# A change to a kernel

A Trainium2 kernel in raw Bass. Each change is traced through the code before it is run; then its result is given, and at the end why.

## The inputs

From the reference program:

~~~python
D_MODEL = 1024
BATCH = 1
SEQ = 512
DEPTH = 1
CHUNK = 64
QBLOCK = 128
PEER_BLOCK = 128
D_MIX = D_MODEL
SSD_WIDTH = D_MIX // 2
SSD_HEAD_DIM = 64
SSD_HEADS = SSD_WIDTH // SSD_HEAD_DIM
SSD_GROUPS = 2
SSD_HPG = SSD_HEADS // SSD_GROUPS
SSD_STATE = 128
SSD_CONV = 4
SSD_CONV_CH = SSD_WIDTH + 2 * SSD_GROUPS * SSD_STATE
DIFF_WIDTH = D_MIX - SSD_WIDTH
DIFF_HEAD_DIM = 64
DIFF_HEADS = DIFF_WIDTH // (2 * DIFF_HEAD_DIM)
ROPE_THETA = 10000.0
IN_WIDTH = SSD_WIDTH + SSD_CONV_CH + SSD_HEADS + 3 * DIFF_WIDTH
PEER_HEADS = 8
PEER_NKEYS = 128
PEER_EXPERTS = PEER_NKEYS * PEER_NKEYS
PEER_TOPK = 16
PEER_QDIM = 256
PEER_HALF = PEER_QDIM // 2
PLE_DIM = 256
EPS = 1e-6
kernel_name = "hybrid_ssd_diffattn_peer_block"
~~~

The reference program's inputs, by name, type and shape:

~~~text
x: float32 [1, 512, 1024]
p: float32 [1, 1, 512, 256]
positions: int32 [1, 512]
norm_mix_g: float32 [1, 1024]
w_in: float32 [1, 1024, 3080]
conv_w: float32 [1, 4, 1024]
conv_b: float32 [1, 1024]
dt_bias: float32 [1, 8]
a_log: float32 [1, 8]
d_skip: float32 [1, 8]
ssd_norm_g: float32 [1, 512]
q_norm_g: float32 [1, 64]
k_norm_g: float32 [1, 64]
lam_vecs: float32 [1, 4, 64]
diff_norm_g: float32 [1, 128]
w_out: float32 [1, 1024, 1024]
norm_ffn_g: float32 [1, 1024]
peer_wq: float32 [1, 1024, 2048]
peer_k1: float32 [1, 128, 128]
peer_k2: float32 [1, 128, 128]
peer_u: float32 [1, 16384, 1024]
peer_v: float32 [1, 16384, 1024]
ple_proj: float32 [1, 256, 1024]
ple_norm_g: float32 [1, 1024]
ple_gate_norm_g: float32 [1, 1024]
ple_gate_w: float32 [1, 1024, 1024]
~~~

## The kernel

This version passes the check below. Parts that the changes do not touch are left out, as marked.

~~~python
import collections
import functools
import math
from contextlib import ExitStack
import numpy as np
import concourse.bass as bass
from concourse import mybir
F32 = mybir.dt.float32
F32R = mybir.dt.float32r
I32 = mybir.dt.int32
BF16 = mybir.dt.bfloat16
U32 = mybir.dt.uint32
ALU = mybir.AluOpType
ACT = mybir.ActivationFunctionType
AX = mybir.AxisListType
P = 128
T = 512
D = 1024
TB = T // P
DC = D // P
HD = 64
SSD_H, SSD_G, SSD_N, SSD_W = 8, 2, 128, 512
HPG = SSD_H // SSD_G
TAPS = 4
DIFF_H = 4
CHUNK = 64
XBC_C = 1024 // P
PH, NK, TOPK = 8, 128, 16
LISTS = 2 * PH
# ... lines 30 to 38 left out
EPS = 1e-6
# ... lines 40 to 48 left out
K_ID, K_TRI, K_NEG, K_IOTA, K_URO, K_NRO, K_INV = 0, 128, 256, 384, 512, 640, 704
K_END = 736
R_DTB, R_ALOG, R_DSK, R_QG, R_KG, R_LAM, R_DG, R_SG = 0, 8, 16, 24, 88, 152, 408, 536
R_END = 1048
C_MIX, C_FFN, C_GATE, C_CW, C_CB = 0, 8, 16, 24, 56
# ... lines 54 to 58 left out
KB = 1024
# ... lines 60 to 67 left out
DOTS_EXP, DOTS_PRE = 4, 9
XT = 16
XG = P // XT
# ... lines 71 to 76 stand in the diff
        eng.wait_ge(sem, value)
class Line:
    def __init__(self, eng, sem):
        self.eng, self.sem, self.count, self.last = eng, sem, {}, None
    def did(self, ins, sem=None):
        sem = sem or self.sem
        n = self.count[id(sem)] = self.count.get(id(sem), 0) + 1
        ins.then_inc(sem, 1)
        self.last = (sem, n)
    def settle(self):
        self.eng.wait_ge(*self.last)
def col(ap, i):
    return ap[:, i:i + 1]
def spread_last(ap, n):
    return ap.unsqueeze(len(ap.shape)).to_broadcast([*ap.shape, n])
class Semaphores:
    def __init__(self, nc):
        self.nc, self.all = nc, []
    def __call__(self, name):
        self.all.append(self.nc.alloc_semaphore(name))
# ... lines 97 to 100 left out
class Weights:
    WIDTH = 256
    PIECE = 2
    def __init__(self, sb, new_sem, tag, count, raw=None, hi=None, lo=None, first_in_pieces=False):
        self.count, self.pieces = count, DC // self.PIECE if first_in_pieces else 1
        ring = lambda name, dtype: [t[:, i, :, :] for t in [sb(f"{tag}_w_{name}", [P, 2, DC, self.WIDTH], dtype)] for i in range(2)]
        self.raw = raw or ring("raw", F32)
        self.hi = hi or ring("hi", F32R)
        self.lo = lo or ring("lo", F32R)
        self.loaded, self.hi_ready, self.lo_ready = (
            [new_sem(f"{tag}_w_{n}{i}") for i in range(2)] for n in ("loaded", "hi_ready", "lo_ready"))
        self.piece_loaded = [new_sem(f"{tag}_w_piece{k}") for k in range(self.pieces if first_in_pieces else 0)]
# ... lines 113 to 116 left out
    def cuts(self, n):
        return n // 2 + 1 + (self.pieces - 1 if n % 2 == 0 else 0)
    def load_first(self, sp, src):
        src = src.rearrange("p (c n) -> p c n", c=DC)
# ... lines 121 to 132 stand in the diff
        if n >= 2:
            sp.wait_ge(self.lo_ready[n % 2], self.cuts(n - 2))
        sp.dma_start(self.raw[n % 2], src.rearrange("p (c n) -> p c n", c=DC)).then_inc(self.loaded[n % 2], 16)
    def cut_one(self, pool, n):
        s = n % 2
        pool.wait_ge(self.loaded[s], 16 * (n // 2 + (self.pieces == 1 or s == 1)))
# ... lines 139 to 157 stand in the diff
        if high:
# ... lines 159 to 166 stand in the diff
            last = low_product(d)
    if high:
        for d in blocks:
# ... lines 170 to 177 stand in the diff
    for d in range(DC):
# ... lines 179 to 199 stand in the diff
def mixer_tiles():
    out = []
# ... lines 202 to 220 stand in the diff
            add(("s", i, c), "probs_ready", 2 * i + c + 1, SCORE_BANKS)
    scores_of(0)
    for i in range(units + 2):
# ... lines 224 to 234 left out
        elif i < E_AT + TB:
            j = 2 * (i - E_AT) + 1
            add(("e", j), "e_ready", 2 * j + 2, FILL_BANKS)
# ... lines 238 to 244 stand in the diff
        add(("xsT", t), "xs_ready", t + 1, AHEAD_BANKS)
        add(("bc", t), "ecs_ready", t + 1, AHEAD_BANKS)
# ... lines 247 to 251 left out
    for t in range(TB):
# ... lines 253 to 259 left out
        if t == 0:
            for k in range(Z_EARLY, TB):
                add(("z", TB + k), "z_copied", TB + k - Z_EARLY + 1, AHEAD_BANKS)
# ... lines 263 to 279 stand in the diff
    hn_hi, hn_lo = hn
    dense = lambda t, d: t[:, d, P:P + DS]
    for d in range(DC):
        pe.matmul(out, hi[:, d * P:(d + 1) * P], dense(hn_hi, d), start=(d == 0), stop=False)
        pe.matmul(out, hi[:, d * P:(d + 1) * P], dense(hn_lo, d), start=False, stop=False)
    pe.wait_ge(*lo_ready)
    for d in range(DC):
        last = pe.matmul(out, lo[:, d * P:(d + 1) * P], dense(hn_hi, d), start=False, stop=(d == DC - 1))
    return last
class Banks:
    def __init__(self, psum, tiles, sems, done, skip=0):
        self.psum, self.sems, self.done, self.skip = psum, sems, done, skip
        self.index, self.place, self.before = {}, {}, {}
        turn, last = collections.Counter(), {}
        for n, (name, ready, value, ring) in enumerate(tiles):
# ... lines 295 to 300 left out
    def at(self, *name):
        return self.psum[:, self.place[name], :]
    def take(self, pe, *name):
        if self.before[name]:
            s, v = self.before[name]
            pe.wait_ge(self.sems[s], v)
        return self.at(*name)
    def filled(self, eng, *name):
        eng.wait_ge(self.done, self.index[name] + 1 - self.skip)
        return self.at(*name)
def mixer_and_retrieval(nc, shared, io, h_dram, e_dram, hx_dram):
    h = shared["h"]
    con, cols = shared["con"], shared["cols"]
    hn_hi, hn_lo, scores, hn_at = (shared[k] for k in ("hn_hi", "hn_lo", "scores", "hn_at"))
# ... lines 315 to 319 left out
    N_Q = N_OUT + 4
    new_sem = Semaphores(nc)
    with ExitStack() as ctx:
        sb = lambda n, s, d=F32: ctx.enter_context(nc.sbuf_tensor(n, s, d))
        names = ["high_ready", "nT_ready", "x_again", "wdt_hi_ready", "wdt_lo_ready", "conv_done", "dtT_ready", "dtraw_done", "v_ready", "z_copied", "z_ready", "qkT_ready", "xs_ready",
                 "btok_ready", "ncs_ready", "decay_ready", "m_ready", "y_ready", "state_ready", "probs_ready",
                 "attnT_ready", "o_ready", "h_ready", "const_loaded", "dtw_loaded", "pe_tile", "act_line",
                 "dve_line", "sumsq_ready", "root_ready", "xn_ready", "sine_asked", "sine_ready",
# ... lines 328 to 334 stand in the diff
        x_loaded = [new_sem(f"m_x_loaded{t}") for t in range(TB)]
        psum = shared["psum"]
        bank = Banks(psum, mixer_tiles(), sem, sem["pe_tile"])
        ring_at = nc.sbuf_base
        weights = Weights(sb, new_sem, "m", N_Q + LISTS // 2, first_in_pieces=True)
# ... lines 340 to 342 left out
        tile_loaded, hi_ready, lo_ready, tile_used = (shared[k] for k in ("tile_loaded", "hi_ready", "lo_ready", "tile_used"))
# ... lines 344 to 357 left out
        nT_hi = sb("m_nT_hi", [P, DC, T], F32R)
        nT_lo = sb("m_nT_lo", [P, DC, T], F32R)
        nT = (nT_hi, nT_lo)
        qx = nc.alloc_sbuf_tensor_at("r_qx", [P, LISTS, T], F32, offset=qx_at)
        mix = h
        at = lambda n, s, kb, d=F32: nc.alloc_sbuf_tensor_at(n, s, d, offset=hn_at + kb * KB)
        zs = at("m_zs", [P, TB, SSD_W], 0)
# ... lines 365 to 369 left out
        qkT = at("m_qkT", [P, 2 * DIFF_H, T], 48)
        e = at("e_raw", [P, TB, D], 16)
        pin = at("e_p", [P, TB, PLE], 0)
        yd = [at(f"m_yd_{part}", [P, DC // 2, T], 48 + 8 * i, F32R) for i, part in enumerate(("hi", "lo"))]
        y_part = lambda part, d: nT[part][:, d, :] if d < DC // 2 else yd[part][:, d - DC // 2, :]
        ang = sb("m_ang", [P, 5, TB, HD // 2])
        x_in = xbcT[:, :, :].rearrange("p c t -> p (c t)").rearrange("p (t d) -> p t d", t=TB)
# ... lines 377 to 383 left out
        dtT = ropeB[0:SSD_H, 0, :]
# ... lines 385 to 403 left out
        ident = con[:, K_ID:K_ID + P]
        xn = lambda t: qn[:, t, :, :].rearrange("p a n -> p (a n)")
        keys = ang[:, :, :, :].rearrange("p a t r -> p (a t r)")[:, 0:2 * NK].rearrange("p (a k) -> p a k", a=2)
        gain = ropeA[:, :, :].rearrange("p a n -> p (a n)")
        ss, root, rstd = (small[:, 4 * i:4 * i + 4] for i in range(3))
        eps, eps_out = small[:, 56:57], small[:, 57:58]
        ssq, rootq, rstdq = (fin[:, i, :] for i in range(3))
        qks = sb("m_qks", [P, 4, 4 * TB, 4])
        hsq, hst = qks[:, 0, 0:TB, :], qks[:, 1, 0:4, :]
# ... lines 413 to 416 left out
        kT = lambda hh: qkT[:, DIFF_H + hh, :]
        units = [(b, hh) for b in range(TB) for hh in range(DIFF_H)]
        block = ctx.enter_context(nc.Block())
        @block.sync
        def _(sp):
# ... lines 422 to 432 stand in the diff
            sp.dma_start(wdt[:, :, :], io["w_dt"].rearrange("p (c n) -> p c n", c=DC)).then_inc(sem["dtw_loaded"], 16)
            for n in range(2, N_PLE):
                weights.load(sp, n, io["w_in"][n])
                if n == 2:
                    sp.dma_start(pin[:, :, :], io["p"].rearrange("(t p) d -> p t d", p=P)).then_inc(sem["p_loaded"], 16)
# ... lines 438 to 443 left out
                sp.dma_start(e_dram[t], e[:, t, :]).then_inc(sem["e_stored"], 16)
# ... lines 445 to 455 left out
            sp.wait_ge(sem["h_ready"], 2 * TB)
# ... lines 457 to 460 left out
            for n in range(N_Q + LISTS // 2 - 2, N_Q + LISTS // 2):
                sp.wait_ge(weights.lo_ready[n % 2], weights.cuts(n))
                for s in (2 * (n % 2), 2 * (n % 2) + 1):
                    sp.dma_start(u_raw[:, s, :], io["u_t"][s]).then_inc(tile_loaded[s], 16)
            sp.wait_ge(sem["h_stored"], 16 * TB)
            sp.wait_ge(sem["row_ready"], 2)
            sp.dma_start(hx_dram, xn(TB - 1)[P - XT:P, :]).then_inc(sem["late_stored"], 16)
# ... lines 468 to 474 stand in the diff
            pool.wait_ge(sem["wdt_hi_ready"], 1)
            pool.tensor_tensor(wdt_lo[:, :, :], wdt[:, :, :], wdt_hi[:, :, :].bitcast(F32), ALU.subtract).then_inc(sem["wdt_lo_ready"], 1)
# ... lines 477 to 482 stand in the diff
                pool.tensor_tensor(u_lo[:, s, :], u_raw[:, s, :], u_hi[:, s, :].bitcast(F32), ALU.subtract).then_inc(lo_ready[s], 1)
        @block.tensor
# ... lines 485 to 510 stand in the diff
                        for b in range(TB):
                            last = pe.transpose(out[:, b * 8:b * 8 + 8], dtT[:, b * P:(b + 1) * P], ident[0:SSD_H, 0:SSD_H])
                        tile_done(last)
            pe.wait_ge(sem["qk_ready"], 4 * TB)
# ... lines 515 to 533 left out
            def layer_input(j):
                t, half = j // 2, j % 2
                w = [part.rearrange("p c n -> p (c n)").rearrange("p (c n) -> p c n", c=PC) for part in weights.ready(pe, N_PLE)]
                pe.wait_ge(sem["pT_ready"], PC)
                out = bank.take(pe, "e", j)
                cs, tok = slice(half * 512, (half + 1) * 512), slice(t * P, (t + 1) * P)
# ... lines 540 to 544 left out
            def scan_input(c, part):
                w = weights.ready(pe, N_XBC + c // 2)
                out = bank.at("xbc", c) if part else bank.take(pe, "xbc", c)
                last = product(pe, out, lambda part, d: w[part][:, d, (c % 2) * P:(c % 2 + 1) * P], lambda part, d: nT[part][:, d, :],
                               blocks=range(part * DC // 2, (part + 1) * DC // 2), opens=not part, closes=bool(part))
# ... lines 550 to 559 left out
            pe.wait_ge(sem["qkT_ready"], 2 * DIFF_H)
            pe.wait_ge(sem["v_ready"], 2 * TB)
# ... lines 562 to 596 left out
                               made=(sem["nT_ready"], DC // 2), blocks=range(DC // 2, DC), closes=False)
# ... lines 598 to 602 left out
                                  made=(sem["nT_ready"], DC + DC // 2), high=(sem["high_ready"], DC + DC // 2) if half == t == 0 else None,
                                  blocks=range(DC // 2), opens=False))
            turn_outputs("yTd", DC // 2, sem["mix_ready"], 1)
# ... lines 606 to 633 left out
            def scan_block(t):
                tok = slice(t * P, (t + 1) * P)
# ... lines 636 to 670 left out
            turn_outputs("yTs", 0, sem["scan_ready"], SSD_G)
            attn_sums(0, 3)
            for t in range(TB):
                scan_sums(0, t)
            for t in range(TB):
# ... lines 676 to 688 stand in the diff
            pe.wait_ge(sem["qT_ready"], LISTS)
            for i in range(TB * LISTS // 4):
                t, f0 = i // 4, (i % 4) * 4
                out = bank.take(pe, "ps", i)
                for j in range(4):
                    last = pe.matmul(out[:, j * NK:(j + 1) * NK], qx[:, f0 + j, t * P:(t + 1) * P], keys[:, j % 2, :], start=True, stop=True)
                tile_done(last)
            pe.wait_ge(hi_ready[0], 1)
            score_products(pe, bank.take(pe, "u", 0)[:, 0:DS], u_hi[:, 0, :], u_lo[:, 0, :], hn, (lo_ready[0], 1)).then_inc(tile_used[0], 1)
        @block.scalar
        def _(act):
# ... lines 700 to 712 stand in the diff
            me.did(act.activation(ang[:, 3, :, :], ang[:, 0, :, :], ACT.Sin, scale=0.5), sem["sine_ready"])
            me.did(act.activation(ang[:, 4, :, :], ang[:, 0, :, :], ACT.Sin), sem["sine_ready"])
            for i in range(4 * TB):
                src = bank.filled(act, "qk"[i // (2 * TB)], i % (2 * TB))[:, 0:256]
                if i:
# ... lines 718 to 721 left out
            me.did(act.copy(dtT, bank.filled(act, "dtT", 0)[0:SSD_H, :]), sem["dtT_ready"])
# ... lines 723 to 729 left out
                me.did(act.copy(v[:, t, half * 256:(half + 1) * 256], src), sem["v_ready"])
# ... lines 731 to 736 left out
                    me.did(act.activation(qkT[:, i, :], src, ACT.Copy, scale=HD ** -0.5), sem["qkT_ready"])
                else:
                    me.did(act.copy(qkT[:, i, :], src), sem["qkT_ready"])
            for c in range(PC):
                me.did(act.copy(pT_hi[:, c, :], bank.filled(act, "pT", c)), sem["pThi_ready"])
# ... lines 742 to 747 left out
            for i in range(len(units) + 2):
# ... lines 749 to 770 left out
                if 0 <= i - 2:
# ... lines 772 to 776 left out
                    me.did(act.activation(ropeA[:, 0, 0:P], src[:, 0:P], ACT.Square, scale=red[:, (i - 2) % 8, 6:7],
                                          accum_out=col(ssq, 8 + i - 2)), sem["o_squared"])
# ... lines 779 to 781 left out
            me.did(act.activation(rootq[:, 8:24], ssq[:, 8:24], ACT.Sqrt, scale=1.0 / (P * OUT_SCALE ** 2), bias=eps_out), sem["fin_root"])
            for c in range(XBC_C):
# ... lines 784 to 802 stand in the diff
                    act.wait_ge(sem["mix_ready"], TB)
                for g in range(SSD_G):
                    src = bank.filled(act, "csb", t, g)
                    if t >= 2:
                        act.wait_ge(sem["m_ready"], 2 * t - 3 + g)
                        act.wait_ge(sem["xdt_ready"], 2 * t - 2)
                    for r in range(HPG):
                        hh = g * HPG + r
                        me.did(act.activation(decs[t % 2][:, g, r, :], src[:, r * P:(r + 1) * P], ACT.Exp, bias=dts[:, X_NCS, t, hh:hh + 1]))
                    me.did(act.activation(ecl[:, t, g * HPG:(g + 1) * HPG], src.rearrange("p (r l) -> p r l", r=HPG)[:, :, P - 1], ACT.Exp),
                           sem["decay_ready"])
# ... lines 814 to 827 left out
                me.did(act.activation(zs[:, t, 256:512], zs[:, t, 256:512], ACT.Silu), sem["z_ready"])
# ... lines 829 to 836 left out
            for c in range(DC // 2):
                me.did(act.copy(nT_hi[:, c, :], bank.filled(act, "yTs", c)), sem["high_ready"])
            act.wait_ge(sem["e_sums"], 1)
            me.did(act.activation(rootq[:, 24:28], rstdq[:, 24:28], ACT.Sqrt, scale=1.0 / D, bias=eps), sem["e_root"])
            for i in range(2 * TB):
                half, t = i // TB, i % TB
                cs = slice(half * 512, (half + 1) * 512)
# ... lines 844 to 851 stand in the diff
            weights.unused(act, N_Q - 1)
            for f in range(LISTS):
                src = bank.filled(act, "pq", f)
                me.did(act.copy(qx[:, f, :], src), sem["qT_ready"])
            for s in range(U_FIRST):
                act.wait_ge(tile_loaded[s], 16)
                act.copy(u_hi[:, s, :], u_raw[:, s, :]).then_inc(hi_ready[s], 1)
        @block.vector
        def _(dve):
            me = Line(dve, sem["dve_line"])
            def step(ins, s=None):
                me.did(ins, s)
                me.settle()
# ... lines 865 to 874 stand in the diff
                me.did(dve.scalar_tensor_tensor(nT_lo[:, c, :], bank.at("xT", c), col(cols, C_MIX + c), nT_hi[:, c, :].bitcast(F32), ALU.mult, ALU.subtract),
                       sem["nT_ready"])
            dve.wait_ge(sem["con_loaded"], 16)
            dve.wait_ge(sem["const_loaded"], 32)
            step(dve.tensor_copy(posf[:, :], posi[:, :]))
            A0, A1, A2 = (ang[:, i, :, :] for i in range(3))
            inv = con[:, K_INV:K_INV + 32].unsqueeze(1).to_broadcast([P, TB, 32])
            step(dve.tensor_tensor(A0, inv, spread_last(posf[:, :], 32), ALU.mult))
            step(dve.tensor_scalar(A1, A0, INV_2PI, None, ALU.mult))
            step(dve.tensor_scalar(A2, A1, MAGIC, None, ALU.add))
            step(dve.tensor_scalar(A1, A2, MAGIC, None, ALU.subtract))
# ... lines 886 to 921 left out
                                       ra.rearrange("p (h d) -> p h d", d=HD), spread_last(qks[:, 3, i, :], HD), ALU.mult), sem["qk_ready"])
# ... lines 923 to 927 left out
            step(dve.tensor_tensor(DT(X_DT), src[:, 0:32].rearrange("p (t n) -> p t n", t=TB), bias, ALU.add), sem["dtraw_done"])
# ... lines 929 to 948 left out
                me.did(dve.tensor_tensor(pT_lo[:, c, :], bank.at("pT", c), pT_hi[:, c, :].bitcast(F32), ALU.subtract), sem["pT_ready"])
# ... lines 950 to 992 left out
                dve.wait_ge(sem["high_ready"], DC + c + 1)
                me.did(dve.tensor_tensor(yd[1][:, c, :], bank.at("yTd", c), yd[0][:, c, :].bitcast(F32), ALU.subtract), sem["nT_ready"])
# ... lines 995 to 1011 left out
            for t in range(TB):
# ... lines 1013 to 1026 left out
                        step(dve.tensor_tensor(state[:, :], state[:, :], src, ALU.add), sem["state_ready"])
                if t:
                    src = bank.filled(dve, "yo", t)
# ... lines 1030 to 1036 stand in the diff
            me.settle()
            for t in range(TB):
                if t in (0, TB - 1):
                    dve.wait_ge(sem["ssd_root"], 1 + (t > 0))
                    ns = slice(0, 2 * (TB - 1)) if t == 0 else slice(2 * (TB - 1), 2 * TB)
# ... lines 1042 to 1047 left out
                dve.wait_ge(sem["high_ready"], DC + DC // 2 + c + 1)
                me.did(dve.tensor_tensor(nT_lo[:, c, :], bank.at("yTs", c), nT_hi[:, c, :].bitcast(F32), ALU.subtract), sem["nT_ready"])
# ... lines 1050 to 1054 left out
            for half in range(2):
                for t in range(TB):
                    src = bank.filled(dve, "h", half * TB + t)
# ... lines 1058 to 1068 stand in the diff
                me.did(dve.scalar_tensor_tensor(hn_lo[:, c, :], bank.at("hnT", c), col(cols, C_FFN + c), hn_hi[:, c, :].bitcast(F32),
                                                ALU.mult, ALU.subtract), sem["hn_ready"])
            dve.wait_ge(sem["gain_loaded"], 16)
            dve.wait_ge(sem["h_stored"], 16 * TB)
            me.did(dve.tensor_tensor(h[:, TB - 1, :], xn(0), gain, ALU.mult), sem["row_ready"])
            dve.wait_ge(sem["pe_tile"], bank.index[("hnT", DC - 1)] + 1)
            me.did(dve.tensor_tensor(xn(TB - 1), xn(TB - 1), gain, ALU.mult), sem["row_ready"])
            for i in range(TB * LISTS // 4):
                src = bank.filled(dve, "ps", i)
                me.did(dve.tensor_copy(scores[:, i // 4, (i % 4) * 4:(i % 4) * 4 + 4, :], src.rearrange("p (l k) -> p l k", k=NK)),
                       sem["scores_ready"])
    new_sem.free()
def experts_and_embedding(nc, new_sem, shared, io, act_dram, gate_dram, h_dram, e_dram, hx_dram, xi_dram, xa_dram, out):
    con, hn_hi, hn_lo, scores, h = (shared[k] for k in ("con", "hn_hi", "hn_lo", "scores", "h"))
    hn_row = h[:, TB - 1, :]
    OPS = 5 * LISTS + 3 + 2 * len(BLOCKS) + 5 * PH + 2 + 6 + 4
# ... lines 1085 to 1089 left out
    with ExitStack() as ctx:
        sb = lambda n, s, d=F32: ctx.enter_context(nc.sbuf_tensor(n, s, d))
        S = lambda n: new_sem("s_" + n)
        ring = lambda n, k: [S(f"{n}{i}") for i in range(k)]
        tile_loaded, hi_ready, lo_ready, tile_used = (shared[k] for k in ("tile_loaded", "hi_ready", "lo_ready", "tile_used"))
# ... lines 1095 to 1100 left out
        ones_set, hx_loaded, x_known, x_stored, x_loaded = (S(n) for n in ("ones_set", "hx_loaded", "x_known", "x_stored", "x_loaded"))
# ... lines 1102 to 1112 left out
        outs = [psum[:, o, :] for o in (2, 3, 6, 7, 0, 1)]
# ... lines 1114 to 1116 left out
        raw, hi, lo = (shared[k] for k in ("raw", "hi", "lo"))
# ... lines 1118 to 1137 left out
        at = 0
# ... lines 1139 to 1141 left out
        for name, bank, at_col, n in (("left", 2, 0, PAIRS), ("leftf", 2, PAIRS, PAIRS), ("cand0", 3, 0, PH * CAND),
                                      ("cand1", 6, 0, PH * CAND), ("cid", 7, 0, PH * CAND), ("posf", 2, 2 * PAIRS, PAIRS)):
# ... lines 1144 to 1150 left out
        posf, left, leftf = (cut[n].rearrange("p (h k) -> p h k", h=PH) for n in ("posf", "left", "leftf"))
# ... lines 1152 to 1176 left out
        at = lambda name, shape, offset, dtype=F32: nc.alloc_sbuf_tensor_at(name, shape, dtype, offset=offset)
        W = [P, DC, Weights.WIDTH]
# ... lines 1179 to 1186 left out
        nT_hi = at("e_nT_hi", [P, DC, T], raw_at, F32R)
        nT_lo = at("e_nT_lo", [P, DC, T], lo_at, F32R)
# ... lines 1189 to 1192 left out
        cols, e_rstd = shared["cols"], shared["e_rstd"]
        E = lambda n: new_sem("e_" + n)
        sem = {n: E(n) for n in ("sq_ready", "ms_ready", "root_ready", "rstd_ready", "one_set", "high_ready", "nT_ready", "gate_ready", "added",
                                 "stored", "pe_tile", "half_summed", "e_loaded", "gain_loaded", "out_done", "dve_line")}
# ... lines 1197 to 1201 left out
        bank = Banks(psum, tiles, sem, sem["pe_tile"], skip=8)
        g_weights.last_products([(sem["half_summed"], TB), bank.end("g", TB - 1), (sem["half_summed"], 2 * TB), bank.end("g", 2 * TB - 1)])
        v_rows = io["v_t"].rearrange("i p d -> (i p) d")
        ident, iota = con[:, K_ID:K_ID + P], con[:, K_IOTA:K_IOTA + P]
# ... lines 1206 to 1370 left out
                def add(o, s, ww, vv, start=False, stop=False):
                    t, half = o // 2, o % 2
                    return pe.matmul(outs[o], ww[:, par, s, t * P:(t + 1) * P], vv[:, s, half * 512:(half + 1) * 512], start=start, stop=stop)
# ... lines 1374 to 1417 left out
                                   made=(sem["nT_ready"], 0) if half == t == 0 else None, high=(sem["high_ready"], 0) if n == t == 0 else None,
# ... lines 1419 to 1517 left out
                act.activation(nT_hi[:, c, :], src, ACT.Copy, scale=col(cols, C_GATE + c)).then_inc(sem["high_ready"], 1)
# ... lines 1519 to 1522 left out
            act.wait_ge(sem["rstd_ready"], 1)
# ... lines 1524 to 1626 left out
            def step(ins):
                nonlocal done
                ins.then_inc(dve_line, 1)
                done += 1
                dve.wait_ge(dve_line, done)
# ... lines 1632 to 1724 left out
            def step(ins, s=None):
                me.did(ins, s)
                me.settle()
# ... lines 1728 to 1741 left out
                dve.wait_ge(sem["high_ready"], c + 1)
                me.did(dve.scalar_tensor_tensor(nT_lo[:, c, :], bank.at("nT", c), col(cols, C_GATE + c), nT_hi[:, c, :].bitcast(F32),
                                                ALU.mult, ALU.subtract), sem["nT_ready"])
# ... lines 1745 to 1747 left out
            step(dve.reciprocal(st[:, 3, :, 0:1], st[:, 2, :, 0:1]), sem["rstd_ready"])
# ... lines 1749 to 1758 left out
def block_kernel(nc, io, out):
# ... lines 1760 to 1766 left out
    with ExitStack() as ctx:
        sb = lambda c, n, s, d=F32: c.enter_context(nc.sbuf_tensor(n, s, d))
# ... lines 1769 to 1771 left out
        shared["hn_hi"] = sb(ctx, "hn_hi", [P, DC, T], F32R)
        shared["hn_lo"] = sb(ctx, "hn_lo", [P, DC, T], F32R)
        shared["scores"] = sb(ctx, "scores", [P, TB, LISTS, NK])
        shared["psum"] = ctx.enter_context(nc.psum_tensor("psum", [P, 8, 512], F32))
# ... lines 1776 to 1781 left out
    con = np.zeros((P, K_END), np.float32)
# ... lines 1783 to 1832 left out
    io = {k[3:]: nc.dram_tensor(k, v.shape, mybir.dt.from_np(v.dtype), kind="ExternalInput").ap() for k, v in arrays.items()}
# ... lines 1834 to 1837 left out
~~~

## The check

Each version is built for the chip and then run in the instruction-level simulator with its race detector on. The run must end, and the outputs must be finite and agree with the reference within bounds. A version can fail by a data race, a semaphore race, a deadlock, NaN or inf, wrong values, a read of memory that it has not written, or a refusal by the build. The simulator fills memory that was never written with NaN and refuses most reads of bytes that still belong to an earlier tile.

## Change 1, to the kernel above

~~~diff
--- before.py
+++ after.py
@@ -71,6 +71,7 @@
 XK = PAIRS // XG
 DS = DT - XT
 E_AT, Z_AT, Z_EARLY = 8, 12, 2
+X_LATE, H_LATE = 2, 1
 DOT_AT = (0, 1, 2, 3, 4, 6, 8, 9, 11, 12, 13, 14, 15, 16, 17, 18)
 def reached(eng, sem, value):
     if not (isinstance(value, int) and value <= 0):
@@ -121,12 +122,19 @@
         for k in range(self.pieces):
             cs = slice(k * self.PIECE, (k + 1) * self.PIECE)
             sp.dma_start(self.raw[0][:, cs, :], src[:, cs, :]).then_inc(self.piece_loaded[k], 16)
-    def cut_first(self, pool):
+    def last_piece_high(self, act):
+        cs = slice((self.pieces - 1) * self.PIECE, self.pieces * self.PIECE)
+        act.wait_ge(self.piece_loaded[self.pieces - 1], 16)
+        return act.copy(self.hi[0][:, cs, :], self.raw[0][:, cs, :])
+    def cut_first(self, pool, last_high):
         for k in range(self.pieces):
             cs = slice(k * self.PIECE, (k + 1) * self.PIECE)
             pool.wait_ge(self.piece_loaded[k], 16)
-            pool.tensor_scalar(self.hi[0][:, cs, :], self.raw[0][:, cs, :], 1.0, 1.0, ALU.mult, ALU.mult).then_inc(self.hi_ready[0], 1)
-            pool.wait_ge(self.hi_ready[0], k + 1)
+            if k == self.pieces - 1:
+                pool.wait_ge(last_high, 1)
+            else:
+                pool.tensor_scalar(self.hi[0][:, cs, :], self.raw[0][:, cs, :], 1.0, 1.0, ALU.mult, ALU.mult).then_inc(self.hi_ready[0], 1)
+                pool.wait_ge(self.hi_ready[0], k + 1)
             pool.tensor_tensor(self.lo[0][:, cs, :], self.raw[0][:, cs, :], self.hi[0][:, cs, :].bitcast(F32), ALU.subtract)\
                 .then_inc(self.lo_ready[0], 1)
     def load(self, sp, n, src):
@@ -139,19 +147,17 @@
         if n >= 2:
             self.unused(pool, n - 2)
         pool.tensor_scalar(self.hi[s], self.raw[s], 1.0, 1.0, ALU.mult, ALU.mult).then_inc(self.hi_ready[s], 1)
-        pool.wait_ge(self.hi_ready[s], self.cuts(n))
+        pool.wait_ge(self.hi_ready[s], self.cuts(n) - (self.pieces > 1 and s == 0))
         pool.tensor_tensor(self.lo[s], self.raw[s], self.hi[s].bitcast(F32), ALU.subtract).then_inc(self.lo_ready[s], 1)
     def cut(self, pool):
-        if self.pieces > 1:
-            self.cut_first(pool)
-        for n in range(self.pieces > 1, self.count):
+        for n in range(self.count):
             self.cut_one(pool, n)
     def ready(self, pe, n):
         pe.wait_ge(self.lo_ready[n % 2], self.cuts(n))
         return self.hi[n % 2], self.lo[n % 2]
 def wide(parts):
     return [w.rearrange("p c n -> p (c n)").rearrange("p (c n) -> p c n", c=DC // 2) for w in parts]
-def product(pe, out, left, right, made=None, high=None, cut_in=None, blocks=range(DC), opens=True, closes=True):
+def product(pe, out, left, right, made=None, high=None, blocks=range(DC), opens=True, closes=True):
     def low_product(d):
         return pe.matmul(out, left(1, d), right(0, d), start=False, stop=closes and d == blocks[-1])
     for d in blocks:
@@ -159,8 +165,6 @@
             pe.wait_ge(high[0], high[1] + d + 1)
         elif made:
             pe.wait_ge(made[0], made[1] + d + 1)
-        if cut_in and d % Weights.PIECE == 0:
-            pe.wait_ge(cut_in, d // Weights.PIECE + 1)
         pe.matmul(out, left(0, d), right(0, d), start=opens and d == blocks[0], stop=False)
         pe.matmul(out, left(0, d), right(1, d), start=False, stop=False)
         if not high:
@@ -170,8 +174,12 @@
             pe.wait_ge(made[0], made[1] + d + 1)
             last = low_product(d)
     return last
-def moving_product(pe, out, left, right, made, high):
+def moving_product(pe, out, left, right, made, high, late):
+    n_late, turn_late = late
     for d in range(DC):
+        if d == DC - n_late:
+            for c in range(d, DC):
+                turn_late(c)
         pe.wait_ge(high, d + 1)
         pe.matmul(out, left(0, d), right(0, d), start=(d == 0), stop=False)
         pe.matmul(out, left(1, d), right(0, d), start=False, stop=False)
@@ -179,21 +187,28 @@
         pe.wait_ge(made, d + 1)
         last = pe.matmul(out, left(0, d), right(1, d), start=False, stop=(d == DC - 1))
     return last
-def turn_blocks(pe, bank, name, made, per_block, src, ident):
+def turn_blocks(pe, bank, name, made, per_block, src, ident, late=0, last_half=None, spans=2):
     outs = {}
     def turn(t, c):
         if c not in outs:
             outs[c] = bank.take(pe, name, c)
         return pe.transpose(outs[c][:, t * P:(t + 1) * P], src(t, c), ident)
-    for half in range(2):
+    for span in range(spans):
         for t in range(TB - 1):
             pe.wait_ge(made, per_block * (t + 1))
-            for c in range(half * DC // 2, (half + 1) * DC // 2):
+            for c in range(span * DC // spans, min((span + 1) * DC // spans, DC - late)):
                 turn(t, c)
     pe.wait_ge(made, per_block * TB)
-    for c in range(DC):
+    for c in range(DC - late):
+        if last_half and c == DC // 2:
+            pe.wait_ge(last_half, 1)
         turn(TB - 1, c).then_inc(bank.done, 1)
-EIGHT = tuple(range(8))
+    def turn_late(c):
+        for t in range(TB):
+            last = turn(t, c)
+        last.then_inc(bank.done, 1)
+    return turn_late
+FROM_ONE, FROM_TWO = (1, 2, 3, 4, 5, 6, 7, 0), (2, 3, 4, 5, 6, 7, 0, 1)
 SCORE_BANKS, FILL_BANKS, TURN_BANK, OUT_BANK = (0, 1, 2, 3), (4, 5), (6,), (7,)
 AHEAD_BANKS, CB_BANK, Y_BANK, YO_BANK, STATE_BANK = (2, 3, 7), (1,), (4,), (5,), (6,)
 FROM_FOUR = (4, 5, 6, 7, 0, 1, 2, 3)
@@ -202,19 +217,19 @@
     def add(name, ready, value, ring):
         out.append((name, ready, value, ring))
     for c in range(DC):
-        add(("xT", c), "nT_ready", c + 1, EIGHT)
+        add(("xT", c), "nT_ready", c + 1, (c if c < DC - X_LATE else c - (DC - X_LATE),))
     for name, base in (("q", 0), ("k", 2 * TB)):
         for i in range(2 * TB):
-            add((name, i), "qk_ready", base + i + 1, EIGHT)
-    add(("dtT", 0), "dtT_ready", 1, EIGHT)
+            add((name, i), "qk_ready", base + i + 1, (DC - X_LATE + i,) if name == "q" and i < X_LATE else FROM_TWO)
+    add(("dtT", 0), "dtT_ready", 1, FROM_TWO)
     for i in range(2 * TB):
-        add(("v", i), "v_ready", i + 1, EIGHT)
+        add(("v", i), "v_ready", i + 1, FROM_TWO)
         if i == 1:
-            add(("dt", 0), "dtraw_done", 1, EIGHT)
+            add(("dt", 0), "dtraw_done", 1, FROM_TWO)
     for i in range(2 * DIFF_H):
-        add(("qkT", i), "qkT_ready", i + 1, EIGHT)
+        add(("qkT", i), "qkT_ready", i + 1, FROM_TWO)
     for c in range(PC):
-        add(("pT", c), "pT_ready", c + 1, EIGHT)
+        add(("pT", c), "pT_ready", c + 1, FROM_TWO)
     units = TB * DIFF_H
     def scores_of(i):
         for c in range(2):
@@ -238,7 +253,7 @@
         elif i < Z_AT + TB:
             add(("z", i - Z_AT), "z_copied", i - Z_AT + 1, FILL_BANKS)
     for t in range(Z_EARLY):
-        add(("z", TB + t), "z_ready", TB + t + 1, (4, 7))
+        add(("z", TB + t), "z_ready", t + 1, (4, 7))
     for c in range(DC // 2):
         add(("yTd", c), "nT_ready", DC + c + 1, (0, 1, 5, 6))
     def scan_ahead(t):
@@ -263,17 +278,17 @@
         if t + 2 < TB:
             scan_ahead(t + 2)
     for c in range(DC // 2):
-        add(("yTs", c), "nT_ready", DC + DC // 2 + c + 1, (4, 5, 6, 7))
+        add(("yTs", c), "nT_ready", DC + DC // 2 + c + 1, (4, 5, 6, 1))
     for t in range(TB):
-        add(("h", t), "h_ready", t + 1, (t,))
+        add(("h", t), "h_ready", t + 1, (7 if t == 1 else t,))
     for t in range(TB):
         add(("h", TB + t), "h_ready", TB + t + 1, FROM_FOUR)
     for c in range(DC):
-        add(("hnT", c), "hn_ready", c + 1, FROM_FOUR)
+        add(("hnT", c), "hn_ready", c + 1, (c if c < DC - H_LATE else 0,))
     for f in range(LISTS):
-        add(("pq", f), "qT_ready", f + 1, FROM_FOUR)
+        add(("pq", f), "qT_ready", f + 1, FROM_ONE if f else (7,))
     for i in range(TB * LISTS // 4):
-        add(("ps", i), "scores_ready", i + 1, FROM_FOUR)
+        add(("ps", i), "scores_ready", i + 1, FROM_ONE)
     add(("u", 0), "scores_ready", TB * LISTS // 4, (0,))
     return out
 def score_products(pe, out, hi, lo, hn, lo_ready):
@@ -328,7 +343,7 @@
                  "qksq_ready", "qksum_ready", "qkroot_ready", "qk_ready", "xbc_ready", "abs_ready", "edt_ready",
                  "dt_asked", "lam_asked", "lam_exp", "xdt_ready", "ecs_ready", "attn_ready", "bias_ready",
                  "fin_sq", "fin_root", "mix_ready", "aexp_ready", "alog_go",
-                 "hsq_ready", "hsum_ready", "hroot_ready", "hxn_ready", "hhigh_ready", "hn_ready", "qT_ready", "scores_ready",
+                 "ident_loaded", "x_squared", "rstd_ready", "x_last", "cut_high", "hbase_ready", "hrstd_ready", "hxn_last", "hsq_ready", "hroot_ready", "hxn_ready", "hhigh_ready", "hn_ready", "qT_ready", "scores_ready",
                  "k_loaded", "gain_loaded", "h_stored", "row_ready", "late_stored", "con_loaded", "cols_loaded", "p_loaded", "pThi_ready", "pT_ready", "e_ready", "e_stored",
                  "scan_ready", "eps_set", "ssd_sums", "ssd_root", "o_squared", "e_sums", "e_root", "mask_set", "attn_summed", "gated", "y_added"]
         sem = {n: new_sem("m_" + n) for n in names}
@@ -422,11 +437,12 @@
             def load_x(t):
                 sp.dma_start(x_in[:, t, :], io["x"][t * P:(t + 1) * P, :]).then_inc(x_loaded[t], 16)
             load_x(0)
-            sp.dma_start(con[:, :], io["consts"]).then_inc(sem["con_loaded"], 16)
+            sp.dma_start(con[:, 0:P], io["consts"][:, 0:P]).then_inc(sem["ident_loaded"], 16)
             for t in range(1, TB):
                 load_x(t)
             sp.dma_start(cols[:, :], io["cols"]).then_inc(sem["cols_loaded"], 16)
             weights.load_first(sp, io["w_in"][0])
+            sp.dma_start(con[:, P:K_END], io["consts"][:, P:K_END]).then_inc(sem["con_loaded"], 16)
             sp.dma_start(rows[:, :], io["rows"]).then_inc(sem["const_loaded"], 16)
             sp.dma_start(posi[:, :], io["positions"]).then_inc(sem["const_loaded"], 16)
             weights.load(sp, 1, io["w_in"][1])
@@ -468,7 +484,7 @@
             sp.wait_ge(sem["late_stored"], 16)
         @block.gpsimd
         def _(pool):
-            weights.cut_first(pool)
+            weights.cut_first(pool, sem["cut_high"])
             weights.cut_one(pool, 1)
             pool.wait_ge(sem["dtw_loaded"], 16)
             pool.tensor_copy(wdt_hi[:, :, :], wdt[:, :, :]).then_inc(sem["wdt_hi_ready"], 1)
@@ -477,6 +493,7 @@
             for n in range(2, N_Q + LISTS // 2):
                 if n == N_Q + 1:
                     pool.wait_ge(sem["hxn_ready"], TB)
+                    pool.wait_ge(sem["hxn_last"], 1)
                 weights.cut_one(pool, n)
             for s in range(U_FIRST):
                 pool.wait_ge(hi_ready[s], 1)
@@ -485,26 +502,49 @@
         def _(pe):
             def tile_done(ins):
                 ins.then_inc(sem["pe_tile"], 1)
-            pe.wait_ge(sem["con_loaded"], 16)
-            turn_blocks(pe, bank, "xT", sem["xn_ready"], 1, lambda t, c: mix[:, t, c * P:(c + 1) * P], ident)
-            def project(n, name, half, t, made=None, high=None, cut_in=None, part=None):
-                w = (weights.hi[0], weights.lo[0]) if cut_in else weights.ready(pe, n)
+            pe.wait_ge(sem["ident_loaded"], 16)
+            turn_late = turn_blocks(pe, bank, "xT", sem["xn_ready"], 1, lambda t, c: mix[:, t, c * P:(c + 1) * P], ident,
+                                 late=X_LATE, last_half=sem["x_last"], spans=1)
+            def project(n, name, half, t, part=None):
+                w = weights.ready(pe, n)
                 out = (bank.at if part else functools.partial(bank.take, pe))(name, half * TB + t)[:, 0:256]
                 blocks = range(DC) if part is None else range(part * DC // 2, (part + 1) * DC // 2)
                 last = product(pe, out, lambda part, d: nT[part][:, d, t * P:(t + 1) * P], lambda part, d: w[part][:, d, :],
-                               made=made, high=high, cut_in=cut_in, blocks=blocks, opens=not part, closes=part != 0)
+                               blocks=blocks, opens=not part, closes=part != 0)
                 if part != 0:
                     tile_done(last)
+            def first_projections():
+                w = (weights.hi[0], weights.lo[0])
+                tok = lambda t: slice(t * P, (t + 1) * P)
+                outs = []
+                for d in range(DC):
+                    if d == DC - X_LATE:
+                        for c in range(d, DC):
+                            turn_late(c)
+                    pe.wait_ge(sem["high_ready"], d + 1)
+                    if d % Weights.PIECE == 0:
+                        pe.wait_ge(weights.lo_ready[0], d // Weights.PIECE + 1)
+                    for t in range(2):
+                        if d == 0:
+                            outs.append(bank.take(pe, "q", t)[:, 0:256])
+                        pe.matmul(outs[t], nT_hi[:, d, tok(t)], w[0][:, d, :], start=(d == 0), stop=False)
+                        pe.matmul(outs[t], nT_hi[:, d, tok(t)], w[1][:, d, :], start=False, stop=False)
+                for d in range(DC):
+                    pe.wait_ge(sem["nT_ready"], d + 1)
+                    for t in range(2):
+                        last = pe.matmul(outs[t], nT_lo[:, d, tok(t)], w[0][:, d, :], start=False, stop=(d == DC - 1))
+                        if d == DC - 1:
+                            tile_done(last)
             for n in range(N_XBC):
+                if n == 0:
+                    first_projections()
                 if n == 4:
                     pe.wait_ge(sem["wdt_lo_ready"], 1)
                     out = bank.take(pe, "dtT", 0)
                     wd = (wdt_hi, wdt_lo)
                     tile_done(product(pe, out[0:SSD_H, :], lambda part, d: wd[part][:, d, :], lambda part, d: nT[part][:, d, :]))
-                for t in range(TB):
-                    project(n, "qkv"[n // 2], n % 2, t, made=(sem["nT_ready"], 0) if n == t == 0 else None,
-                            high=(sem["high_ready"], 0) if n == t == 0 else None,
-                            cut_in=weights.lo_ready[0] if n == t == 0 else None)
+                for t in range(2 if n == 0 else 0, TB):
+                    project(n, "qkv"[n // 2], n % 2, t)
                     if n == 4 and t == 1:
                         pe.wait_ge(sem["dtT_ready"], 1)
                         out = bank.take(pe, "dt", 0)
@@ -676,13 +716,14 @@
                 attn_sums(1, t)
             for t in range(TB):
                 scan_sums(1, t)
-            turn_blocks(pe, bank, "hnT", sem["hxn_ready"], 1, lambda t, c: xn(t)[:, c * P:(c + 1) * P], ident)
+            turn_late = turn_blocks(pe, bank, "hnT", sem["hxn_ready"], 1, lambda t, c: xn(t)[:, c * P:(c + 1) * P], ident,
+                                 late=H_LATE, last_half=sem["hxn_last"])
             for f in range(LISTS):
                 w = weights.ready(pe, N_Q + f // 2)
                 out = bank.take(pe, "pq", f)
                 sides = (lambda part, d: w[part][:, d, (f % 2) * P:(f % 2 + 1) * P]), (lambda part, d: hn[part][:, d, :])
                 if f == 0:
-                    tile_done(moving_product(pe, out, *sides, sem["hn_ready"], sem["hhigh_ready"]))
+                    tile_done(moving_product(pe, out, *sides, sem["hn_ready"], sem["hhigh_ready"], late=(H_LATE, turn_late)))
                 else:
                     tile_done(product(pe, out, *sides))
             pe.wait_ge(sem["k_loaded"], 16)
@@ -700,13 +741,26 @@
             me = Line(act, sem["act_line"])
             act.wait_ge(sem["eps_set"], 2)
             me.did(act.activation(small[:, 58:59], eps, ACT.Sqrt))
-            for t in range(TB):
+            def square_x(t):
                 act.wait_ge(x_loaded[t], 16)
                 me.did(act.activation(mix[:, t, :], x_in[:, t, :], ACT.Square, accum_out=col(ss, t)), sem["sumsq_ready"])
                 me.settle()
+            def root_x(t):
                 me.did(act.activation(col(root, t), col(ss, t), ACT.Sqrt, scale=1.0 / D, bias=eps), sem["root_ready"])
+            square_x(0)
+            root_x(0)
+            square_x(2)
+            act.wait_ge(sem["x_squared"], 1)
+            root_x(1)
+            root_x(2)
+            act.wait_ge(sem["x_squared"], 2)
+            root_x(3)
+            act.wait_ge(sem["rstd_ready"], TB)
+            me.did(act.activation(mix[:, TB - 1, 512:D], x_in[:, TB - 1, 512:D], ACT.Copy, scale=col(rstd, TB - 1)), sem["x_last"])
             act.wait_ge(sem["cols_loaded"], 16)
             for c in range(DC):
+                if c == 2:
+                    me.did(weights.last_piece_high(act), sem["cut_high"])
                 src = bank.filled(act, "xT", c)
                 me.did(act.activation(nT_hi[:, c, :], src, ACT.Copy, scale=col(cols, C_MIX + c)), sem["high_ready"])
             act.wait_ge(sem["sine_asked"], 1)
@@ -784,19 +838,24 @@
                 act.wait_ge(sem["conv_done"], c + 1)
                 me.did(act.activation(xbcT[:, c, :], xbcT[:, c, :], ACT.Silu), sem["xbc_ready"])
             act.wait_ge(sem["z_copied"], TB)
-            for t in range(TB):
-                me.did(act.activation(zs[:, t, 0:256], zs[:, t, 0:256], ACT.Silu), sem["z_ready"])
             for t in range(Z_EARLY):
                 me.did(act.activation(zs[:, t, 256:512], bank.filled(act, "z", TB + t)[:, 0:256], ACT.Silu), sem["z_ready"])
-            for c in range(DC // 2):
-                me.did(act.copy(yd[0][:, c, :], bank.filled(act, "yTd", c)), sem["high_ready"])
-            act.wait_ge(sem["e_stored"], 16 * TB)
-            def decays(t):
+            def take_scan(t):
                 src = bank.filled(act, "xsT", t)
                 me.did(act.copy(xs[:, t, :], src), sem["xs_ready"])
                 src = bank.filled(act, "bc", t)
                 me.did(act.copy(btok[:, t, :], src[:, 0:SSD_G * SSD_N]), sem["btok_ready"])
                 me.did(act.activation(dts[:, X_NCS, t, :], src[:, 256:256 + SSD_H], ACT.Copy, scale=-1.0), sem["ncs_ready"])
+            act.wait_ge(sem["e_stored"], 16 * TB)
+            take_scan(0)
+            for c in range(DC // 2):
+                me.did(act.copy(yd[0][:, c, :], bank.filled(act, "yTd", c)), sem["high_ready"])
+            for t in range(TB):
+                me.did(act.activation(zs[:, t, 0:256], zs[:, t, 0:256], ACT.Silu), sem["z_ready"])
+            def decays(t):
+                if t:
+                    take_scan(t)
+                src = bank.at("bc", t)
                 me.did(act.activation(dts[:, X_ECS, t, :], src[:, 256:256 + SSD_H], ACT.Exp), sem["ecs_ready"])
                 act.wait_ge(sem["ncs_ready"], t + 1)
                 if t == 1:
@@ -844,8 +903,13 @@
                 act.wait_ge(sem["h_ready"], i + 1)
                 me.did(act.activation(xn(t)[:, cs], h[:, t, cs], ACT.Square, accum_out=hsq[:, t, half:half + 1]), sem["hsq_ready"])
                 if half:
-                    act.wait_ge(sem["hsum_ready"], t + 1)
-                    me.did(act.activation(hst[:, 2, t:t + 1], hst[:, 0, t:t + 1], ACT.Sqrt, scale=1.0 / D, bias=eps), sem["hroot_ready"])
+                    act.wait_ge(sem["hbase_ready"], 1)
+                    act.wait_ge(sem["hsq_ready"], i + 1)
+                    me.did(act.activation(hst[:, 2, t:t + 1], hsq[:, t, 1:2], ACT.Sqrt, scale=1.0 / D, bias=hst[:, 1, t:t + 1]), sem["hroot_ready"])
+                    act.wait_ge(sem["hrstd_ready"], t + 1)
+                    ds = slice(512 if t == TB - 1 else 0, D)
+                    me.did(act.activation(xn(t)[:, ds], h[:, t, ds], ACT.Copy, scale=hst[:, 3, t:t + 1]),
+                           sem["hxn_last" if t == TB - 1 else "hxn_ready"])
             for c in range(DC):
                 src = bank.filled(act, "hnT", c)
                 me.did(act.activation(hn_hi[:, c, :], src, ACT.Copy, scale=col(cols, C_FFN + c)), sem["hhigh_ready"])
@@ -865,10 +929,16 @@
             dve.memset(eps, EPS).then_inc(sem["eps_set"], 1)
             dve.memset(eps_out, EPS / OUT_SCALE ** 2).then_inc(sem["eps_set"], 1)
             for t in range(TB):
+                if t == 1:
+                    for u in (1, 3):
+                        dve.wait_ge(x_loaded[u], 16)
+                        me.did(dve.tensor_tensor_reduce(mix[:, u, :], x_in[:, u, :], x_in[:, u, :], 1.0, 0.0, ALU.mult, ALU.add, col(ss, u)),
+                               sem["x_squared"])
                 dve.wait_ge(x_loaded[t], 16)
                 dve.wait_ge(sem["root_ready"], t + 1)
-                step(dve.reciprocal(col(rstd, t), col(root, t)))
-                me.did(dve.tensor_scalar(mix[:, t, :], x_in[:, t, :], col(rstd, t), None, ALU.mult), sem["xn_ready"])
+                step(dve.reciprocal(col(rstd, t), col(root, t)), sem["rstd_ready"])
+                ds = slice(0, 512 if t == TB - 1 else D)
+                me.did(dve.tensor_scalar(mix[:, t, ds], x_in[:, t, ds], col(rstd, t), None, ALU.mult), sem["xn_ready"])
             dve.wait_ge(sem["cols_loaded"], 16)
             for c in range(DC):
                 dve.wait_ge(sem["high_ready"], c + 1)
@@ -1030,7 +1100,7 @@
                     dve.wait_ge(sem["ecs_ready"], t + 1)
                     step(dve.tensor_tensor(h8(ropeA[:, 0, :]), h8(src), spread_last(dts[:, X_ECS, t, :], HD), ALU.mult))
                     step(dve.tensor_tensor(ym, ym, ropeA[:, 0, :], ALU.add), sem["y_ready"])
-                dve.wait_ge(sem["z_ready"], TB + t + 1)
+                dve.wait_ge(sem["z_ready"], max(TB + t + 1, TB + Z_EARLY))
                 me.did(dve.tensor_tensor(ym, ym, zs[:, t, :], ALU.mult), sem["gated"])
                 if t + 1 < TB:
                     pass_through(t + 1)
@@ -1058,11 +1128,12 @@
                     hv = h[:, t, half * 512:(half + 1) * 512]
                     me.did(dve.tensor_tensor(hv, hv, src, ALU.add), sem["h_ready"])
                     if half:
-                        dve.wait_ge(sem["hsq_ready"], TB + t + 1)
-                        me.did(dve.tensor_reduce(hst[:, 0, t:t + 1], hsq[:, t, 0:2], AX.X, ALU.add), sem["hsum_ready"])
                         dve.wait_ge(sem["hroot_ready"], t + 1)
-                        step(dve.reciprocal(hst[:, 3, t:t + 1], hst[:, 2, t:t + 1]))
-                        me.did(dve.tensor_scalar(xn(t), h[:, t, :], hst[:, 3, t:t + 1], None, ALU.mult), sem["hxn_ready"])
+                        step(dve.reciprocal(hst[:, 3, t:t + 1], hst[:, 2, t:t + 1]), sem["hrstd_ready"])
+                if half == 0:
+                    dve.wait_ge(sem["hsq_ready"], TB)
+                    me.did(dve.tensor_scalar(hst[:, 1, 0:TB], hsq[:, 0:TB, 0], 1.0 / D, EPS, ALU.mult, ALU.add), sem["hbase_ready"])
+            me.did(dve.tensor_scalar(xn(TB - 1)[:, 0:512], h[:, TB - 1, 0:512], hst[:, 3, TB - 1:TB], None, ALU.mult), sem["hxn_ready"])
             dve.wait_ge(sem["e_stored"], 16 * TB)
             for c in range(DC):
                 dve.wait_ge(sem["hhigh_ready"], c + 1)
~~~

### Trace

1. The hunks in order.
- Constants `X_LATE, H_LATE = 2, 1`.
- `Weights`: ScalarE cuts the last piece of `hi[0]` under `cut_high`, and the `hi_ready` target changes in `cut_one`.
- `product` loses `cut_in`. `moving_product` and `turn_blocks` gain late columns and `last_half`.
- PSUM rings: `xT`, `q`, yTs, `h(1)`, `hnT`, `pq`, `ps` are re-placed. The `z` release value becomes `t + 1`.
- Semaphore names are added and `hsum_ready` goes.
- `con` is loaded by two DMAs.
- Pool waits on `hxn_last`.
- PE gets `first_projections`.
- ACT and DVE share the squares, the last row of `mix`, and `xn`.
- ACT moves `take_scan(0)` ahead of the `yTd` copies and the first-half Silus. DVE's gate wait becomes `max(...)`.

2. Weight pieces. `pieces` = 8 // 2 = 4. Pool cuts k = 0, 1, 2, so `hi_ready[0]` reaches 3. At k = 3 it waits `last_high` 1, then writes lo and `lo_ready[0]` reaches 4. For n = 2, `cuts` = 1 + 1 + 3 = 5. The high cut brings `hi_ready[0]` to 4, and the wait is 5 - 1 = 4. For n = 4, 6 - 1 = 5 is met by the fifth increment. Slot 1 subtracts 0. Is `hi[0][:, 6:8]` ordered for PE? PE waits `lo_ready[0]` 4 at d = 6, which follows `cut_high`. The load for n = 2 waits `lo_ready` 4, so ACT's read of raw is over. Closed.

3. Norm of x. ACT squares rows 0 and 2. DVE squares 1 and 3 after finishing row 0. ACT roots 1 after `x_squared` 1 and root 3 after 2, so `root_ready` counts 1 to 4 in row order. Can the two engines wait on each other? DVE row 0 needs only root 0, issued before ACT's first `x_squared` wait. No cycle. DVE overwrites its own squares in `mix[:, 1]` after `root_ready` 2, which follows `x_squared` 1. ACT writes `mix[:, 3, 512:D]` after `rstd_ready` 4, so that reciprocal and DVE's square are complete. DVE takes columns 0 to 511, disjoint.

4. First turn. `spans=1` and `late=2` give c = 0..5 for rows 0 to 2. Row 3 waits `xn_ready` 4, and at c = 4 `x_last` 1, exactly where ACT's half begins. Columns 6 and 7 run later on the same queue, after that wait. Banks: `xT` 0..5 in 0..5, 6 and 7 in 0 and 1 after `nT_ready` 1 and 2; `q` 0 and 1 open in 6 and 7. Does the done counter keep list order? The first six turns, then late 6 and 7, then q0 and q1 after the low products: yes.

5. Is there a cycle at d = 6? PE needs `nT_ready` 1, from DVE's column 0, which needs only ACT's column 0. ACT's stop at c == 2 needs only DMA piece 3. PE then takes `high_ready` 7 and 8, written after the late turns. Each of the two accumulating groups has its own bank, so neither `start` clears the other's bits, as the Trainium skill's PSUM page states for whole-bank zero regions. Later rows follow `nT_ready` 8 on PE. q2..q5 use banks 2..5, q6 and q7 use 6 and 7 after q0 and q1, k0 uses 0 after late column 6.

6. Constants. PE needs only `ident` at the start, and `ident_loaded` covers columns 0 to 127. DVE still waits `con_loaded` before the rotary work. PE's later users of other columns come after `qk_ready` 4 * TB, which follows that wait. Closed.

7. Z and scan. `z_ready`: the two late halves give 1 and 2, four first halves give 6, the remaining two give 7 and 8. The gate waits are 6, 6, 7, 8. Bank 4 or 7 is released at t + 1, correct for the new order. Can `take_scan(0)` block before ACT's `yTd` copies? In the list `xsT` 0 and `bc` 0 follow the four `yTd` tiles, in AHEAD banks 2 and 3, while `yTd` holds 0, 1, 5, 6. Their takes need no `yTd` release. The PE issue order and DVE inputs in between are left out; nothing printed makes `bc` wait for the copies. ACT's `e_stored` wait still precedes the writes, and `bank.at("bc", 0)` is held until `ecs_ready` 1.

8. yTs takes 4, 5, 6, 1, the last after the `cb` user of bank 1. `h(1)` moves to 7, whose last earlier listed user is an AHEAD tile. `h(TB+3)` also lands in 7, after `h_ready` 2, and `h(1)` closes in the first half's sums, before `attn_sums(1, t)`. `hnT` c = 0..6 sit in 0..6, c = 7 in 0 after `hn_ready` 1, and pq0 in 7 after `h_ready` 8. pq1 starts at bank 1, pq7 reuses 7, pq8 uses 0, pq15 ends on 7; ps0 uses 0. `u` still lies in 0.

9. Second norm. After half 0 DVE waits `hsq_ready` 4 and writes `hst[:, 1]` = sum/D + EPS. ACT adds the other half through scale and bias, giving the same root argument as before. It waits `hbase_ready` 1 and its own `hsq_ready` i + 1, covering the accumulator. `hrstd_ready` t + 1 covers the scale. ACT's Copy over `xn(t)` follows both squares by that wait. DVE's half of `xn(3)` follows `hroot_ready` 4. No circular wait: DVE needs the root, ACT then needs the reciprocal.

10. `hxn_ready` now has two writers: ACT for rows 0 to 2, DVE for row 3. Can DVE's increment satisfy PE's wait for 3? DVE's comes after `hroot_ready` 4, whose ACT instruction stands behind the row 2 Copy in ACT's queue. The skill's PSUM page calls that queue strict FIFO, so the row 2 increment comes first. It hangs on completion following that order, which remains the least certain point. ACT's half of row 3 has its own `hxn_last`, so no unordered pair shares a count there.

11. Readers of `xn` and `h`. PE waits `hxn_last` at c = 4, and late c = 7 is after it. DVE overwrites `h[:, 3]` only after the hnT loop, whose `hhigh_ready` values follow ACT's read. The in-place gain waits for `hnT` 7's done count, incremented by its late turn.

12. No step leaves a fault standing. The riskiest new access is the shared `hxn_ready` count, closed by DVE's `hroot_ready` wait and ACT's queue order; next is the moved `take_scan(0)`, partly unseen. The forecast is a pass.

Verdict before the run: it passes the check (chance of passing: 75 in 100).

### Result

The version passed the check.

## Why change 1 passed

A near version failed with a semaphore race:

~~~text
SemaphoreRace: SP (I-81) increments semaphore 191:m_con_loaded from 16 to 32 and is not ordered after PE (I-312)'s wait for it >= 16, which can be met by SP (I-72) (incremented it to 16) and also by this update: on hardware the wait may pass after either.
~~~

From that version to this one (the hunks that bear on the fault; 12 others are left out):

~~~diff
--- before.py
+++ after.py
@@ -338,5 +344,5 @@
                  "dt_asked", "lam_asked", "lam_exp", "xdt_ready", "ecs_ready", "attn_ready", "bias_ready",
                  "fin_sq", "fin_root", "mix_ready", "aexp_ready", "alog_go",
-                 "x_squared", "rstd_ready", "x_last", "x_early", "x_high", "cut_high", "hbase_ready", "hrstd_ready", "hxn_last", "h_early", "h_high", "hsq_ready", "hroot_ready", "hxn_ready", "hhigh_ready", "hn_ready", "qT_ready", "scores_ready",
+                 "ident_loaded", "x_squared", "rstd_ready", "x_last", "cut_high", "hbase_ready", "hrstd_ready", "hxn_last", "hsq_ready", "hroot_ready", "hxn_ready", "hhigh_ready", "hn_ready", "qT_ready", "scores_ready",
                  "k_loaded", "gain_loaded", "h_stored", "row_ready", "late_stored", "con_loaded", "cols_loaded", "p_loaded", "pThi_ready", "pT_ready", "e_ready", "e_stored",
                  "scan_ready", "eps_set", "ssd_sums", "ssd_root", "o_squared", "e_sums", "e_root", "mask_set", "attn_summed", "gated", "y_added"]
@@ -432,5 +438,5 @@
                 sp.dma_start(x_in[:, t, :], io["x"][t * P:(t + 1) * P, :]).then_inc(x_loaded[t], 16)
             load_x(0)
-            sp.dma_start(con[:, 0:P], io["consts"][:, 0:P]).then_inc(sem["con_loaded"], 16)
+            sp.dma_start(con[:, 0:P], io["consts"][:, 0:P]).then_inc(sem["ident_loaded"], 16)
             for t in range(1, TB):
                 load_x(t)
@@ -497,7 +503,7 @@
             def tile_done(ins):
                 ins.then_inc(sem["pe_tile"], 1)
-            pe.wait_ge(sem["con_loaded"], 16)
-            turn_blocks(pe, bank, "xT", sem["xn_ready"], 1, lambda t, c: mix[:, t, c * P:(c + 1) * P], ident,
-                        early=(sem["x_early"], X_EARLY), last_half=sem["x_last"], spans=1)
+            pe.wait_ge(sem["ident_loaded"], 16)
+            turn_late = turn_blocks(pe, bank, "xT", sem["xn_ready"], 1, lambda t, c: mix[:, t, c * P:(c + 1) * P], ident,
+                                 late=X_LATE, last_half=sem["x_last"], spans=1)
             def project(n, name, half, t, part=None):
                 w = weights.ready(pe, n)
@@ -940,14 +941,9 @@
                 me.did(dve.tensor_scalar(mix[:, t, ds], x_in[:, t, ds], col(rstd, t), None, ALU.mult), sem["xn_ready"])
             dve.wait_ge(sem["cols_loaded"], 16)
-            def low_x(c, ts):
-                return dve.scalar_tensor_tensor(nT_lo[:, c, ts], bank.at("xT", c)[:, ts], col(cols, C_MIX + c), nT_hi[:, c, ts].bitcast(F32),
-                                                ALU.mult, ALU.subtract)
-            for c in range(X_EARLY):
-                dve.wait_ge(sem["x_high"], c + 1)
-                me.did(low_x(c, slice(0, EARLY)))
             for c in range(DC):
                 dve.wait_ge(sem["high_ready"], c + 1)
-                me.did(low_x(c, slice(EARLY if c < X_EARLY else 0, T)), sem["nT_ready"])
-            dve.wait_ge(sem["con_loaded"], 32)
+                me.did(dve.scalar_tensor_tensor(nT_lo[:, c, :], bank.at("xT", c), col(cols, C_MIX + c), nT_hi[:, c, :].bitcast(F32), ALU.mult, ALU.subtract),
+                       sem["nT_ready"])
+            dve.wait_ge(sem["con_loaded"], 16)
             dve.wait_ge(sem["const_loaded"], 32)
             step(dve.tensor_copy(posf[:, :], posi[:, :]))
~~~

The easiest place to break was the split of `con` into two DMAs. PE needs only the identity, so it waits for the first part, while SP issues the second with no wait in between. What keeps this right is the separate name: `sp.dma_start(con[:, 0:P], ...).then_inc(sem["ident_loaded"], 16)` pairs with `pe.wait_ge(sem["ident_loaded"], 16)`. `con_loaded` is left to the second part, and DVE's wait for 16 on it has one producer.

The near version's differing lines put the first part on `con_loaded` too: PE waited for 16 and DVE for 32. The message names the second DMA and PE's wait, not DVE's: SP (I-81) raises the count from 16 to 32 unordered with PE (I-312)'s wait, which I-72 or I-81 can meet.

The rule is in the message: a wait must not be meetable by a second update that is ordered neither after the wait nor after the updates that the wait counts. The Trainium skill's DMA page gives the hardware reason: completions of two DMAs in flight that share a semaphore can fill the count before the first has fully landed, so it asks for one semaphore per in-flight slot. PE could then read identity bytes not yet landed (not run on a chip).

A count that the change newly shares between two engines, `hxn_ready`, is ordered: DVE's increment follows `hroot_ready` 4, whose ACT instruction stands behind the row 2 Copy.

The trace in hindsight. Step 6 decided it: it gives `ident_loaded` to PE's identity and `con_loaded` to DVE, so each wait has one source. It closes coverage of the columns but never asks what one shared count would do, which is the near version's fault. Step 12 ranked `hxn_ready` riskiest instead. Step 10 left one doubt, that completion follows ACT's queue order; the pass settles that for the checker only. Recounted and sound: `hi_ready[0]` 4 against 5 - 1, gate waits 6, 6, 7, 8, and ps0 in bank 0. Step 7 rested partly on left-out PE and scan-list lines, step 8 on the left-out `cb` placement, and the ring turns on the left-out body of `Banks`.

To carry over. When one DMA is split so that a consumer can start on its first part, check that the early wait has a semaphore that the later, unordered part does not increment.
